# A change to a kernel

A Trainium2 kernel in raw Bass. Each change is traced through the code before it is run; then its result is given, and at the end why.

## The inputs

From the reference program:

~~~python
D_MODEL = 2048
BATCH = 1
SEQ = 256
DEPTH = 1
D_MIX = D_MODEL
D_SSD = D_MIX // 2
SSD_HEAD_DIM = 64
SSD_HEADS = D_SSD // SSD_HEAD_DIM
SSD_GROUPS = 2
SSD_HEADS_PER_GROUP = SSD_HEADS // SSD_GROUPS
SSD_STATE = 128
SSD_CONV = 5
SSD_CHUNK = 128
SSD_CONV_DIM = D_SSD + 2 * SSD_GROUPS * SSD_STATE
D_POOL = D_MIX - D_SSD
POOL_WINDOWS = (2, 4, 8, 16)
POOL_GROUPS = len(POOL_WINDOWS)
POOL_GROUP_DIM = D_POOL // POOL_GROUPS
D_IN_PROJ = D_SSD + SSD_CONV_DIM + 2 * SSD_HEADS + D_POOL
D_FF = 5632
FFN_CONV = 3
D_PLE = 256
EPS = 1e-6
F32 = jnp.float32
DEPTH_2 = 2
N_MIXERS = 2
N_FOX_LAYERS = (DEPTH_2 + 1) // 2
N_RET_LAYERS = DEPTH_2 // 2
FOX_HEAD_DIM = 128
FOX_HEADS = D_MODEL // FOX_HEAD_DIM
FOX_WIDTH = FOX_HEADS * FOX_HEAD_DIM
FOX_BLOCK = 128
FOX_IN_COLS = 4 * FOX_WIDTH + FOX_HEADS
RET_QK_DIM = 256
RET_HEADS = D_MODEL // RET_QK_DIM
RET_V_DIM = 2 * RET_QK_DIM
RET_QK_WIDTH = RET_HEADS * RET_QK_DIM
RET_V_WIDTH = RET_HEADS * RET_V_DIM
RET_CHUNK = 128
def setup_inputs(seed=0):
    out = dict(first_inputs(seed))
    for name, value in second_inputs(seed + 1).items():
        if name != "x":
            out[name + "_2"] = value
    return out
def setup_inputs(seed=0):
    import zlib
    import numpy as np
    out = dict(_drawn_inputs(seed))
    spreads = {}
    factors = {'mix_norm_pre': 2.675,
     'mix_norm_post': 3.727,
     'ssd_conv_b': 3.243,
     'ssd_norm': 5.015,
     'ffn_norm_pre': 3.505,
     'ffn_norm_post': 4.981,
     'ffn_conv_b': 5.13,
     'ple_norm_pre': 8.0,
     'ple_norm_post': 5.334,
     'fox_q_gain_2': 8.0,
     'fox_k_gain_2': 8.0,
     'ssd_d': 4.978}
    for name, (base, spread) in spreads.items():
        noise = np.random.default_rng([zlib.crc32(name.encode()), seed]).standard_normal(out[name].shape)
        drawn = base * np.exp(spread * noise) if base else spread * noise
        out[name] = __import__('jax').numpy.asarray(drawn.astype(out[name].dtype))
    for name, factor in factors.items():
        out[name] = (out[name] * factor).astype(out[name].dtype)
    return out
~~~

## The kernel

This version passes the check below. Parts that the changes do not touch are left out, as marked.

~~~python
from contextlib import ExitStack
import numpy as np
import concourse.bass as bass
from concourse import mybir
F32 = mybir.dt.float32
FR = mybir.dt.float32r
ALU = mybir.AluOpType
ACT = mybir.ActivationFunctionType
AX = mybir.AxisListType.X
T = 256
D = 2048
KT = D // 128
FF = 5632
FT = FF // 128
NRAW = 5
NHL = 5
AHEAD = 4
ALPHA = 4.0 ** 0.25
NEG = -1.0e30
PCOL = {}
_at = 0
for _name, _n in (("mix_pre", 16), ("mix_post", 16), ("ffn_pre", 16), ("ffn_post", 16), ("ple_pre", 16),
                  ("ple_post", 16), ("conv_w", 60), ("conv_b", 12), ("ssd_d", 8), ("ssd_norm", 8),
                  ("pool_scale", 8), ("fconv_w", 132), ("fconv_b", 44), ("q_gain", 1), ("k_gain", 1),
                  ("ln_g", 32), ("ln_b", 32), ("dt_bias", 32), ("a_log", 32), ("b_f", 16)):
    PCOL[_name] = _at
    _at += _n
# ... lines 28 to 34 stand in the diff
NCON = _at
def shape_constants():
    i = np.arange(128)
    up = (i[:, None] <= i[None, :]).astype(np.float32)
    lo = (i[:, None] >= i[None, :]).astype(np.float32)
# ... lines 40 to 52 stand in the diff
    t = np.arange(T)
    for g, k in enumerate((2, 4, 8, 16)):
        n = np.clip(t + k - k // 2, 0, T) - np.clip(t - k // 2, 0, T)
        cnt[g] = np.float32(1) / n.astype(np.float32)
    rcnt = np.broadcast_to(cnt.reshape(1, 4 * T), (128, 4 * T))
    lg = np.log1p(-np.exp2(-5.0 - np.arange(8, dtype=np.float64)))
    diff = (t[None, :] - t[:, None]).astype(np.float64)
    dec = np.where(diff[None] >= 0, np.exp(np.maximum(diff, 0)[None] * lg[:, None, None]), 0.0) / 16.0
    dec = np.concatenate([dec[:, 0:128, :], dec[:, 128:256, 128:256]], axis=2).astype(np.float32)
    return np.ascontiguousarray(con), np.ascontiguousarray(rcnt), np.ascontiguousarray(dec)
def weight_plan():
    plan = []
    def turned(name, col, ks, cols=256):
        return [(name, col, k0, n, cols) for k0, n in ks]
    full = [(k, 4) for k in range(0, 16, 4)]
    nat = [(k, 2) for k in range(0, 16, 2)]
    def two_first(name, ks, last):
        a, b = turned(name, 0, ks), turned(name, 256, ks)
        n = len(ks) - last
        out = a[:n] + b[:n] + a[n:] + b[n:]
        for c in range(512, D, 256):
            out += turned(name, c, ks)
        return out
    for c in (2048, 2304, 1024, 1280, 1536, 1792):
        plan += turned("w_in", c, full)
        if c == 1024:
            plan.append(("w_in", 2560, 0, 16, 32))
    for g in range(4):
        plan += turned("w_in", 2592 + 256 * g, full)
        if g > 1:
            plan.append((f"pool{g - 2}", 0, 0, 2, 256))
    for c in (0, 256, 512, 768):
        plan += turned("w_in", c, full)
        if c < 512:
            plan.append((f"pool{2 + c // 256}", 0, 0, 2, 256))
# ... lines 88 to 94 left out
    for c in range(0, D, 256):
        plan.append(("w_ple", c, 0, 2, 256))
    for c in range(0, D, 256):
        plan += turned("w_ple_gate", c, full)
    for g in range(4):
# ... lines 100 to 103 left out
        if g == 0:
            plan.append(("fox_w_in", 4 * D, 0, 16, 16))
# ... lines 106 to 123 left out
def block_kernel(nc, a, out):
# ... lines 125 to 129 left out
    with ExitStack() as ctx:
# ... lines 131 to 134 left out
        wlo = [sb(f"wlo{i}", [128, 1024], FR) for i in range(NHL)]
        hT = sb("hT", [128, KT, T])
        xa = sb("xa", [128, KT, 2 * T], FR)
        xb = sb("xb", [128, 24, 2 * T], FR)
        S1 = sb("S1", [128, 16, T])
        S2 = sb("S2", [128, 16, T])
        par = sb("par", [128, NPAR])
        con = sb("con", [128, NCON])
        X = sb("X", [128, 1632])
        rs = sb("rs", [128, T])
        rs2 = sb("rs2", [128, T])
        rsn = sb("rsn", [128, 2])
        acc = sb("acc", [128, T])
        sq = sb("sq", [128, 2, T])
        ev = sb("ev", [128, 6, T])
        sm = sb("sm", [128, 520])
        hot = sb("hot", [16, 16], FR)
        rows = sb("rows", [16, 2, 2 * T], FR)
        rowf = S2[0:16, 8:10, :]
        bank = [ctx.enter_context(nc.psum_tensor(f"bank{i}", [128, 512], F32)) for i in range(8)]
        def pc(name, j=0, n=1):
# ... lines 156 to 162 stand in the diff
        for i in range(NRAW):
            sems[f"raw{i}"] = ctx.enter_context(nc.semaphore(f"s_raw{i}"))
        queue = {n: [] for n in ("pe", "act", "dve", "pool", "sp")}
        count = dict.fromkeys(sems, 0)
        def put(engine, fn, waits, mark=True):
            if mark:
                count[engine] += 1
            queue[engine].append((waits, fn, engine if mark else None, 1))
            return (engine, count[engine])
        def dma(sem, dst, src, waits=()):
            count[sem] += 16
            queue["sp"].append((waits, lambda e: e.dma_start(dst, src), sem, 16))
            return (sem, count[sem])
        def pe(fn, *waits):
            return put("pe", fn, waits)
        def pe_(fn, *waits):
            return put("pe", fn, waits, False)
        def act(fn, *waits):
            return put("act", fn, waits)
        def dve(fn, *waits):
            return put("dve", fn, waits)
        def pool(fn, *waits):
            return put("pool", fn, waits)
        def mm(o, l, r, start, stop=False):
            return lambda e: e.matmul(o, l, r, start=start, stop=stop, skip_group_check=True)
        def tt(o, x, y, op):
            return lambda e: e.tensor_tensor(o, x, y, op)
        def stt(o, x, s, y, op0, op1):
            return lambda e: e.scalar_tensor_tensor(out=o, in0=x, scalar=s, in1=y, op0=op0, op1=op1)
        def ts(o, x, s1, s2, op0, op1=None):
            if op1 is None:
                return lambda e: e.tensor_scalar(o, x, s1, None, op0)
            return lambda e: e.tensor_scalar(o, x, s1, s2, op0, op1)
        def fn(o, x, f, **kw):
            return lambda e: e.activation(o, x, f, **kw)
# ... lines 198 to 202 left out
        def load_piece(i):
            name, col, k0, n, cols = plan[i]
            src = mats[name][k0 * 128:(k0 + n) * 128, col:col + cols].rearrange("(k p) c -> p k c", p=128)
            dst = raw[i % NRAW][:, 0:n * cols].rearrange("p (k c) -> p k c", c=cols)
            waits = split[i - NRAW] if i >= NRAW else ()
            landed[i] = dma(f"raw{i % NRAW}", dst, src, waits)
        def split_piece(i):
# ... lines 210 to 213 left out
            hi = act(fn(h, r, ACT.Copy), landed[i], *free)
            lo = dve(tt(l, r, f32(h), ALU.subtract), landed[i], hi, *free)
            split[i] = (hi, lo)
        state = {"load": 0, "split": 0, "use": 0, "late": 0}
        late = []
        def load_ahead(n=None):
            while state["load"] < min(state["split"] + NRAW if n is None else n, len(plan)):
                if state["load"] >= NRAW and split[state["load"] - NRAW] is None:
# ... lines 222 to 224 left out
        def ahead(n=None):
            for i in range(state["split"], min(state["use"] + AHEAD + 1 if n is None else n, len(plan))):
# ... lines 227 to 229 left out
        def later(n, f):
            state["late"] += 1
            late.append((state["use"] + n, state["late"], f))
# ... lines 233 to 246 left out
        def take(kind):
            base = 0 if kind == "w" else 4
            n = next(base + (turn[kind] + q) % 4 for q in range(4) if freed[base + (turn[kind] + q) % 4] is not None)
            turn[kind] = n - base + 1
            w = freed[n]
            freed[n] = None
            return n, w
        def give(n, *marks):
            freed[n] = marks
        open_banks = {}
        def use(operand, ready, done=None, first=True, last=True, one_half=False):
# ... lines 258 to 264 left out
            if first:
                open_banks[name, col] = [take("w") for _ in range(tiles)]
# ... lines 267 to 322 left out
        def turned(cols, done):
            def narrow_done(j, b, m):
# ... lines 325 to 328 left out
                def turn():
                    b, free = take("x")
                    for t in range(2):
                        m = pe(lambda e, t=t: e.transpose(bank[b][:, cols * t:cols * t + cols], y[:, 128 * t:128 * t + 128],
                                                          ident[0:cols, 0:cols]), m1, con_in, *free)
# ... lines 334 to 337 left out
        def split_tile(dst, x, *waits, scale=None):
            if scale is None:
                hi = act(fn(dst[:, 0:T], x, ACT.Copy), *waits)
                return dve(tt(dst[:, T:2 * T], x, f32(dst[:, 0:T]), ALU.subtract), hi, *waits)
            hi = act(fn(dst[:, 0:T], x, ACT.Copy, scale=scale), *waits)
            return dve(stt(dst[:, T:2 * T], x, scale, f32(dst[:, 0:T]), ALU.mult, ALU.subtract), hi, *waits)
        class Squares:
# ... lines 345 to 348 left out
            def add(self, x, *waits, last=False):
                s = Squares.n % 2
                Squares.n += 1
                m = act(fn(sq[:, s, :], x, ACT.Square), *waits, *Squares.sq_free[s])
                if last:
                    self.rest.append((s, m))
                    return m
                self.add_square(sq[:, s, :], m)
# ... lines 357 to 365 left out
        def root(dst, width, eps, mark, rest=()):
            b, free = take("x")
            m = pe(mm(bank[b][:, 0:T], ones, acc[:, :], True, not rest), mark, *free, con_in)
            last_acc[0] = (m,)
            for s, ready in rest:
                m = pe(mm(bank[b][:, 0:T], ones, sq[:, s, :], False, (s, ready) == rest[-1]), ready)
                Squares.sq_free[s] = (m,)
            return root_of(dst, b, m, width, eps)
        def root_of(dst, b, m, width, eps):
            m = act(fn(dst[:, :], bank[b][:, 0:T], ACT.Sqrt, scale=1.0 / width, bias=eps_ap(eps)), m, *rs_free[id(dst)], eps_in)
# ... lines 376 to 380 left out
        for q in range(4):
            x_in.append(dma(f"x{q}", hT[:, 4 * q:4 * q + 4, :], x_view[:, 4 * q:4 * q + 4, :]))
            load_ahead(q + 1)
        con_in = dma("con", con[:, :], a["con"])
        EPS = {1e-6: sm[:, 516:517], 1e-5: sm[:, 517:518], 128e-6: sm[:, 518:519]}
        def eps_ap(v):
            return EPS[v]
        dve(lambda e: e.memset(sm[:, 516:517], 1e-6))
        dve(lambda e: e.memset(sm[:, 518:519], 128e-6))
        eps_in = dve(lambda e: e.memset(sm[:, 517:518], 1e-5))
        xa_in = [None] * KT
        for j in range(KT):
            xa_in[j] = split_tile(xa[:, j, :], hT[:, j, :], x_in[j // 4], par_in, scale=pc("mix_pre", j))
            if j % 4 == 3:
                ahead(1 + j // 4)
        def squares_while(at, ready, factor):
            sqs = Squares(*last_acc[0])
            def two(j):
                def f():
                    for i in (j, j + 1):
                        at["sq"] = act(fn(S1[:, i, :], hT[:, i, :], ACT.Square), ready(i))
                        sqs.add_square(S1[:, i, :], at["sq"])
                return f
            later(1, lambda: steps(*[two(j) for j in range(0, KT, 2)], lambda: None, lambda: factor(sqs.mark)))
        hot_in = act(fn(hot[:, :], ident[0:16, 0:16], ACT.Copy), con_in)
        mix = {}
        def mix_factor(ready):
            b, free = take("x")
            for t in range(2):
                m = pe(mm(bank[b][:, t:t + 1], acc[:, 128 * t:128 * t + 128], ones[:, 0:1], True, True), ready, con_in, *free)
            m = act(fn(rsn[:, :], bank[b][:, 0:2], ACT.Sqrt, scale=1.0 / D, bias=eps_ap(1e-6)), m, eps_in)
            give(b, m)
            mix["rsn"] = dve(lambda e: e.reciprocal(rsn[:, :], rsn[:, :]), m)
            mix["rs"] = root(rs, D, 1e-6, ready)
        squares_while(mix, lambda j: x_in[j // 4], mix_factor)
        x_used = xa_in[KT - 1]
        hflat = hT[:, :, :].rearrange("p k t -> p (k t)")
        E = [hflat[:, 768 * i:768 * i + 768] for i in range(2)]
        W = [hflat[:, 1536 + 512 * i:1536 + 512 * i + 512] for i in range(2)]
        rcnt = hflat[:, 2560:3584]
        wt = [hflat[:, 3584 + 128 * i:3584 + 128 * i + 128] for i in range(4)]
        def load_counts():
            mix["rc"] = dma("rc", rcnt, a["rcnt"], (x_used, mix["sq"]))
        later(12, load_counts)
        cpad = [X[:, 272 * i:272 * i + 260] for i in range(2)] + [X[:, 550 + 272 * i:550 + 272 * i + 260] for i in range(2)]
# ... lines 426 to 432 stand in the diff
        def xready(k):
            return (xa_in[k],)
        def log1p_exp_neg_abs(z, w, t0, *waits):
            v = [sm[:, t0 + w * i:t0 + w * i + w] for i in range(5)]
            m = act(fn(v[0], z, ACT.Abs), *waits)
            m = act(fn(v[0], v[0], ACT.Exp, scale=-1.0), m)
            m1 = dve(ts(v[1], v[0], 1.0, None, ALU.add), m)
            m2 = act(fn(v[2], v[1], ACT.Ln), m1)
            m3 = dve(ts(v[3], v[1], 1.0, None, ALU.subtract), m1)
            m4 = dve(ts(v[4], v[3], 0.0, None, ALU.is_equal), m3)
            m5 = dve(tt(v[3], v[3], v[4], ALU.add), m4)
            m6 = dve(lambda e: e.reciprocal(v[3], v[3]), m5)
            m7 = dve(tt(v[2], v[2], v[3], ALU.mult), m6, m2)
            m8 = dve(tt(v[2], v[2], v[4], ALU.add), m7)
# ... lines 447 to 453 stand in the diff
            for t in range(2):
                m1 = dve(stt(dtv[:, 32 * t:32 * t + 32], bank[b][:, 32 * t:32 * t + 32], rsn[:, t:t + 1],
                             pc("dt_bias", 0, 32), ALU.mult, ALU.add), m, mix["rsn"], par_in)
            give(b, m1)
            r, m2 = log1p_exp_neg_abs(dtv, 64, 192, m1)
            m3 = dve(stt(dtv, dtv, 0.0, r, ALU.max, ALU.add), m2)
            ea = sm[:, 192:224]
            m4 = act(fn(ea, pc("a_log", 0, 32), ACT.Exp), m2, par_in)
            for t in range(2):
                m5 = dve(stt(da[:, 32 * t:32 * t + 32], dtv[:, 32 * t:32 * t + 32], -1.0, ea, ALU.mult, ALU.mult), m3, m4)
            ssd["dt"] = m5
            later(2, cums)
        def cums():
            up, lo = cc("tri_up"), cc("tri_lo")
            d0f, d0b, d1f, d1b = da[:, 0:16], da[:, 16:32], da[:, 32:48], da[:, 48:64]
            b, free = take("x")
            B = bank[b]
            pe_(mm(B[:, 0:16], up[:, 0:128], d0f, True), ssd["dt"], *free, con_in)
            pe_(mm(B[:, 16:32], lo[:, 128:256], d0b, False))
            pe_(mm(B[:, 16:32], ones, d1b, False))
# ... lines 474 to 482 stand in the diff
            pe_(mm(B[0:16, 128:256], d1f, up[:, 0:128], False))
            pe_(mm(B[0:16, 256:512], d1b, lo[:, 0:256], False))
            m = pe(mm(B[0:16, 256:384], d0b, lo[:, 128:256], False, True))
            m1 = act(fn(rowf[:, :, :].rearrange("p a t -> p (a t)"), B[0:16, :], ACT.Copy), m)
            give(b, m1)
            m2 = act(fn(rows[:, 0, :], rowf[:, :, :].rearrange("p a t -> p (a t)"), ACT.Copy), m1)
            ssd["rows"] = dve(tt(rows[:, 1, :], rowf[:, :, :].rearrange("p a t -> p (a t)"), f32(rows[:, 0, :]),
                                 ALU.subtract), m2)
        conv_in = [None] * 12
        cpad_free = [()] * 4
        def conv_done(c):
            raw_in, ys = [None, None], [None, None]
            lot = 2 if c == 10 else 0
            def done(j, b, m):
                p = cpad[lot + j]
                raw_in[j] = dve(halves(p[:, 2:258], bank[b]), m, *cpad_free[lot + j], pads_in)
                give(b, raw_in[j])
                if j == 1:
                    later({8: 7, 10: 4}.get(c, 1), lambda: steps(scaled, *parts, silu))
            def scaled():
                for j in range(2):
                    p = cpad[lot + j]
                    raw_in[j] = pool(tt(p[:, 2:258], p[:, 2:258], rs[:, :], ALU.mult), raw_in[j], mix["rs"])
            def taps(qs):
                if qs[0] == 0:
                    ys[:] = [ev_take() for j in range(2)]
                m = list(raw_in)
                for q in qs:
                    for j in range(2):
                        p, y, ch = cpad[lot + j], ys[j][1], c + j
                        if q == 0:
                            f = ts(y, p[:, 0:256], pc("conv_w", 5 * ch), pc("conv_b", ch), ALU.mult, ALU.add)
                            m[j] = dve(f, raw_in[j], *ys[j][2])
                        else:
                            f = stt(y, p[:, q:q + 256], pc("conv_w", 5 * ch + q), y, ALU.mult, ALU.add)
                            m[j] = dve(f, m[j])
                        cpad_free[lot + j] = (m[j],)
                raw_in[:] = m
            cuts = (0, 5) if c in (8, 10) else (0, 3, 5)
            parts = [lambda lo=lo, hi=hi: taps(range(lo, hi)) for lo, hi in zip(cuts, cuts[1:])]
            def silu():
                for j in range(2):
                    conv_in[c + j] = act(fn(S1[:, c + j, :], ys[j][1], ACT.Silu), raw_in[j])
# ... lines 526 to 538 stand in the diff
            for s in range(2):
                m = pe(lambda e, s=s: e.transpose(bank[b][:, 128 * s:128 * s + 128], S1[:, c, 128 * s:128 * s + 128], ident),
                       conv_in[c], con_in, *free)
            xnat_in[c] = act(fn(xnat[:, :, 128 * c:128 * c + 128], bank[b][:, 0:256].rearrange("p (s t) -> p s t", s=2),
                                ACT.Copy), m)
            give(b, xnat_in[c])
        E_free, W_free = [(), ()], [(), ()]
        wt_free = [()] * 4
        ybank = {}
        y_in = [None] * 8
        def head_decay(h):
            b, free = take("x")
            B = bank[b]
            hh = hot[:, h:h + 1].broadcast_to((16, 128))
            for d in range(2):
                pe_(mm(B[:, 256 * d:256 * d + 256], hh, rows[:, 0, 256 * d:256 * d + 256], d == 0), ssd["rows"], hot_in, *free)
                m = pe(mm(B[:, 256 * d:256 * d + 256], hh, rows[:, 1, 256 * d:256 * d + 256], False, d == 1))
            def args():
                head_args(h, b, m)
            later(1, args)
# ... lines 559 to 584 stand in the diff
            wt_free[2 * (h % 2)] = (p5,)
            w_in_[h] = p5
            later(2, lambda: head_out(h, p5))
        def head_out(h, ready):
            c = h // 2
            if h % 2 == 0:
                ybank[c] = take("x")
            b, free = ybank[c]
            w = W[h % 2]
            o = bank[b][64 * (h % 2):64 * (h % 2) + 64, 0:256]
            pe_(mm(o, xnat[:, 0, 64 * h:64 * h + 64], w[:, 0:256], True), ready, xnat_in[c], *free)
            m = pe(mm(o, xnat[:, 1, 64 * h:64 * h + 64], w[:, 256:512], False, True))
            W_free[h % 2] = (m,)
            if h % 2:
                y_in[c] = dve(stt(S1[:, c, :], S1[:, c, :], pc("ssd_d", c), bank[b][:, 0:256], ALU.mult, ALU.add), m, xnat_in[c])
                give(b, y_in[c])
        def heads(h):
            if h < 16:
                head_decay(h)
                later(2 + h % 2, lambda: heads(h + 1))
        for c, blk in ((8, 0), (10, 0), (0, 1), (2, 1), (4, 1), (6, 1)):
            block(4, xop, xready, conv_done(c))
# ... lines 607 to 614 stand in the diff
                if c == 0:
                    later(6, lambda: heads(0))
        mixed = [None, None]
        ub_free, up_free = [()], cpad_free[2:4]
        xb_in = [None] * 22
        def pool_done(g):
            win = (2, 4, 8, 16)[g]
            def done(j, b, m):
                p = upad[j]
                m1 = dve(halves(p[:, 8:264], bank[b]), m, pads_in, *up_free[j])
                give(b, m1)
                m2 = pool(tt(p[:, 8:264], p[:, 8:264], rs[:, :], ALU.mult), m1, mix["rs"])
                src, step, k = p, 1, 0
                width = 272
                while step < win:
                    dst = ubuf[k % 2]
                    width -= step
                    m2 = pool(tt(dst[:, 0:width], src[:, 0:width], src[:, step:step + width], ALU.add), m2, *ub_free[0])
                    src, step, k = dst, 2 * step, k + 1
                o = 8 - win // 2
                n, y, free = ev_take()
                m2 = pool(tt(y, src[:, o:o + 256], rcnt[:, 256 * g:256 * g + 256], ALU.mult), m2, mix["rc"], *free)
# ... lines 637 to 646 left out
        def pool_out(g):
            def done(j, b, m):
# ... lines 649 to 653 left out
                def part():
                    xb_in[kt] = split_tile(xb[:, kt, :], y, m1, par_in, scale=pc("pool_scale", 2 * g + j))
# ... lines 656 to 660 left out
        def z_done(c):
            def done(j, b, m):
# ... lines 663 to 665 left out
                m2 = pool(tt(y, y, rs[:, :], ALU.mult), m1, mix["rs"])
# ... lines 667 to 670 left out
                def gated():
                    if y_in[ch] is None:
# ... lines 673 to 675 left out
                    m4 = pool(tt(S1[:, ch, :], S1[:, ch, :], y, ALU.mult), m3, y_in[ch])
                    ev_free[n] = (m4,)
                    grp = ch // 4
                    if ch % 4 == 0:
                        ssd["sq"] = Squares(*last_acc[0])
                    ssd["sq"].add(S1[:, ch, :], m4)
                    if ch % 4 == 3:
                        later(1, lambda: normed(grp, ssd["sq"].mark))
                def normed(grp, mark):
                    k = root(rs2, 512, 1e-6, mark)
                    def part(qs):
                        def f():
                            k1 = [dve(stt(S1[:, q, :], S1[:, q, :], pc("ssd_norm", q), rs2[:, :], ALU.mult, ALU.mult), k)
                                  for q in qs]
                            rs_free[id(rs2)] = (k1[-1],)
                            for q, m in zip(qs, k1):
                                xb_in[q] = split_tile(xb[:, q, :], S1[:, q, :], m)
# ... lines 693 to 710 left out
        def sum_squares_done(j, b, m):
            sqs, waits = mixer["sqs"], mixer["end"]
            if j >= KT - 2:
                read = sqs.add(bank[b][:, 0:T], m, last=True)
                give(b, dve(lambda e: e.tensor_copy(S1[:, j, :], bank[b][:, 0:T]), read, *waits))
                return
            m1 = dve(halves(S1[:, j, :], bank[b]), m, *waits)
            give(b, m1)
            sqs.add(S1[:, j, :], m1)
# ... lines 720 to 729 left out
        def residual(sqs, post, pre, in_use, *waits, between=()):
# ... lines 731 to 735 left out
            def finish(j):
                if pre:
                    hi = act(fn(xa[:, j, 0:T], hT[:, j, :], ACT.Copy, scale=pc(pre, j)), hm[j], *in_use)
                    xa_in[j] = dve(stt(xa[:, j, T:2 * T], hT[:, j, :], pc(pre, j), f32(xa[:, j, 0:T]), ALU.mult,
                                       ALU.subtract), hi, *in_use)
                else:
                    hi = act(fn(xa[:, j, 0:T], hT[:, j, :], ACT.Copy), hm[j], *in_use)
                    xa_in[j] = dve(tt(xa[:, j, T:2 * T], hT[:, j, :], f32(xa[:, j, 0:T]), ALU.subtract), hi, *in_use)
            add = [dve, dve] + [pool] * (KT - 2)
            for j in range(KT):
                t[j] = dve(stt(S1[:, j, :], S1[:, j, :], pc(post, j), rs2[:, :], ALU.mult, ALU.mult), r1)
                hm[j] = add[j](tt(hT[:, j, :], hT[:, j, :], S1[:, j, :], ALU.add), t[j], *waits)
# ... lines 748 to 771 left out
        def gate_done(f):
            got = [None, None]
            def done(j, b, m):
                s = (f + j) % 4
                got[j] = dve(halves(gpad[s][:, 1:257], bank[b]), m, gp_in, *gp_free[s])
                give(b, got[j])
                if j == 1:
                    later(7 if f == 0 else 2, lambda: steps(scaled, taps, gelu))
            def scaled():
                for j in range(2):
                    p = gpad[(f + j) % 4]
                    got[j] = pool(tt(p[:, 1:257], p[:, 1:257], rs[:, :], ALU.mult), got[j], rs_at["rs"])
            def taps():
                for q in range(3):
                    for j in range(2):
# ... lines 787 to 789 left out
                        if q == 0:
                            got[j] = dve(ts(y, p[:, 0:256], pc("fconv_w", 3 * ch), pc("fconv_b", ch), ALU.mult, ALU.add),
                                         got[j], *gb_free[s])
                        else:
                            got[j] = dve(stt(y, p[:, q:q + 256], pc("fconv_w", 3 * ch + q), y, ALU.mult, ALU.add), got[j])
                        gp_free[s] = (got[j],)
            def gelu():
                for j in range(2):
                    y = gbuf[(f + j) % 4]
                    g_in[f + j] = act(fn(y, y, ACT.Gelu_apprx_tanh), got[j])
            return done
        def val_done(f, free):
            def done(j, b, m):
# ... lines 803 to 814 left out
                def high():
                    at["hi"] = act(fn(x[:, 0:T], v, ACT.Copy), at["m"], *free)
                def low():
                    xb_in[ch % 22] = dve(tt(x[:, T:2 * T], v, f32(x[:, 0:T]), ALU.subtract), at["hi"])
# ... lines 819 to 824 left out
        def ff_done(half, *waits):
            def done(j, b, m):
                sqs = ffd["sqs"]
                if half == 0:
                    give(b, dve(halves(S1[:, j, :], bank[b]), m, *waits))
                    return
                if j >= KT - 2:
                    m2 = dve(tt(S1[:, j, :], S1[:, j, :], bank[b][:, 0:T], ALU.add), m)
                    give(b, m2)
                    sqs.add(S1[:, j, :], m2, last=True)
# ... lines 835 to 838 left out
                m2 = pool(tt(S1[:, j, :], S1[:, j, :], y, ALU.add), m1)
                ev_free[n] = (m2,)
                sqs.add(S1[:, j, :], m2)
# ... lines 842 to 862 left out
        def ple_done(c):
            def done(j, b, m):
                pw_in[c + j] = act(fn(S2[:, c + j, :], bank[b][:, 0:T], ACT.Copy), m, *up_end)
# ... lines 866 to 874 left out
        def pgate_done(c):
            def done(j, b, m):
# ... lines 877 to 889 left out
                def gated():
                    m4 = dve(tt(S1[:, c + j, :], y, S2[:, c + j, :], ALU.mult), at["y"], pw_in[c + j], *s1_done)
                    ev_free[n] = (m4,)
                    at["m"] = m4
                def square():
                    ple_sqs.add(S1[:, c + j, :], at["m"], last=c + j >= KT - 2)
# ... lines 896 to 902 left out
        q_t = [S1[:, i, :] for i in range(4)]
        k_t = [S1[:, 4 + i, :] for i in range(4)]
        g_t = [S1[:, 8 + i, :] for i in range(4)]
        v_t = S1[:, 12:16, :].rearrange("p k t -> p (k t)").rearrange("p (s c) -> p s c", s=2)
        P = [X[:, 384 * i:384 * i + 384] for i in range(2)]
        PT = [X[:, 768 + 384 * i:768 + 384 * i + 384] for i in range(2)]
        cn = sm[:, 0:32]
        fz = sm[:, 32:64]
        fox = {}
        s1_end = (("pool", count["pool"]), ("dve", count["dve"]))
        def f_done(b, m):
# ... lines 914 to 917 left out
            m3 = dve(stt(fz, fz, 0.0, r, ALU.min, ALU.subtract), m2)
            def cum():
                up = cc("tri_up")
                b, free = take("x")
                B = bank[b]
                pe_(mm(B[:, 0:16], up[:, 0:128], fz[:, 0:16], True), m3, *free)
                pe_(mm(B[:, 16:32], ones, fz[:, 0:16], False))
                m = pe(mm(B[:, 16:32], up[:, 0:128], fz[:, 16:32], False, True))
                fox["c"] = dve(lambda e: e.tensor_copy(cn, B[:, 0:32]), m)
                give(b, fox["c"])
                b, free = take("x")
                B2 = bank[b]
                pe_(mm(B2[0:16, 0:256], fz[:, 0:16], up[:, 0:256], True), *free)
                m = pe(mm(B2[0:16, 128:256], fz[:, 16:32], up[:, 0:128], False, True))
                m1 = dve(ts(rowf[:, 0, :], B2[0:16, 0:256], -1.0, None, ALU.mult), m)
                give(b, m1)
                m2 = act(fn(rows[:, 0, 0:256], rowf[:, 0, :], ACT.Copy), m1)
# ... lines 935 to 941 left out
        def v_done(j, b, m):
            v_in[j] = act(fn(v_t[:, j, :], bank[b][:, :], ACT.Copy), m, *[x for f in v_free for x in f])
# ... lines 944 to 956 left out
        gains = sm[:, 519:520]
        gains_in = dve(tt(gains, pc("q_gain"), pc("k_gain"), ALU.mult))
        qf = [sm[:, 360 + 2 * i:362 + 2 * i] for i in range(4)]
        qf_in = [None] * 4
        def q_done(i):
            def done(j, b, m):
# ... lines 963 to 966 left out
                def square():
                    at["sq"] = act(fn(sq[:, j, :], d, ACT.Square), q_in[i + j], *Squares.sq_free[j])
                def total():
                    at["b"], free = take("x")
                    for t in range(2):
                        m = pe(mm(bank[at["b"]][:, t:t + 1], sq[:, j, 128 * t:128 * t + 128], ones[:, 0:1], True, True),
                               at["sq"], *free)
                    at["sum"] = m
                    Squares.sq_free[j] = (m,)
                def norm():
                    m4 = act(fn(qf[i + j], bank[at["b"]][:, 0:2], ACT.Sqrt, bias=eps_ap(128e-6)), at["sum"],
# ... lines 978 to 983 left out
        def k_done(i, after):
            def done(j, b, m):
# ... lines 986 to 990 left out
                def square():
                    at["sq"] = act(fn(sq[:, j, :], d, ACT.Square), m1, *Squares.sq_free[j])
                def total():
                    at["b"], free = take("x")
                    at["sum"] = pe(mm(bank[at["b"]][:, 0:T], ones, sq[:, j, :], True, True), at["sq"], *free)
                    Squares.sq_free[j] = (at["sum"],)
                def norm():
                    m4 = act(fn(r, bank[at["b"]][:, 0:T], ACT.Sqrt, scale=1.0 / 128, bias=eps_ap(1e-6)), at["sum"], *rr_free[j])
                    give(at["b"], m4)
                    m5 = dve(lambda e: e.reciprocal(r, r), m4)
                    k_in[i + j] = dve(stt(d, d, gains, r, ALU.mult, ALU.mult), m5, gains_in)
# ... lines 1002 to 1006 left out
        def attend(g, i, free_b):
            h = 4 * g + i
            w = h % 2
            def scores():
                b, free = take("x")
# ... lines 1012 to 1017 left out
                b2, free2 = take("x")
# ... lines 1019 to 1021 left out
                r0 = act(fn(PT[w][:, 0:256], B2[:, 0:256], ACT.Copy), m2, *PT_free[w])
# ... lines 1023 to 1025 left out
            def soft(b, m, r0, at):
                B = bank[b]
                p = P[w]
                mask = cc("mask_qk")
                stat = sm[:, 400 + 8 * w:408 + 8 * w]
                a0 = dve(stt(p[:, 0:128], B[:, 0:128], qf[i][:, 0:1], PT[w][:, 0:128], ALU.mult, ALU.add), m, r0, qf_in[i], *P_free[w])
                a1 = dve(stt(p[:, 128:384], B[:, 128:384], qf[i][:, 1:2], PT[w][:, 0:256], ALU.mult, ALU.add), m)
                qf_free[i] = (a1,)
                give(b, a1)
                a0 = dve(stt(p[:, 0:128], p[:, 0:128], cn[:, h:h + 1], mask[:, 128:256], ALU.add, ALU.add), a0, fox["c"])
                a1 = dve(stt(p[:, 128:384], p[:, 128:384], cn[:, 16 + h:17 + h], mask, ALU.add, ALU.add), a1)
# ... lines 1037 to 1039 left out
            def expo(a2, a3):
                p = P[w]
                stat = sm[:, 400 + 8 * w:408 + 8 * w]
                x0 = act(fn(p[:, 0:128], p[:, 0:128], ACT.Exp, bias=stat[:, 0:1], accum_out=stat[:, 2:3]), a2)
                x1 = act(fn(p[:, 128:384], p[:, 128:384], ACT.Exp, bias=stat[:, 1:2], accum_out=stat[:, 3:4]), a3)
                later(1, lambda: scaled(x0, x1))
            def scaled(x0, x1):
                p = P[w]
                stat = sm[:, 400 + 8 * w:408 + 8 * w]
                z = dve(lambda e: e.reciprocal(stat[:, 4:6], stat[:, 2:4]), x1)
                dve(ts(p[:, 0:128], p[:, 0:128], stat[:, 4:5], None, ALU.mult), z, x0)
                z = dve(ts(p[:, 128:384], p[:, 128:384], stat[:, 5:6], None, ALU.mult), z)
                st_free[w] = (z,)
                later(1, lambda: turn_p(z))
            def turn_p(ready):
                b, free = take("x")
                B = bank[b]
                for n in range(3):
                    m = pe(lambda e, n=n: e.transpose(B[:, 128 * n:128 * n + 128], P[w][:, 128 * n:128 * n + 128], ident),
                           ready, *free)
                P_free[w] = (m,)
                t = act(fn(PT[w][:, 0:384], B[:, 0:384], ACT.Copy), m)
                give(b, t)
                later(1, lambda: values(t))
            def values(ready):
                b, free = take("x")
# ... lines 1066 to 1095 left out
        def add_done(j, b, m):
# ... lines 1097 to 1102 left out
            y2[j] = dve(stt(S2[:, j, :], hT[:, j, :], ALPHA, y, ALU.mult, ALU.add), m1)
# ... lines 1104 to 1117 left out
        def shift():
            b, free = take("x")
            m = pe(mm(bank[b][:, 0:T], ones, acc[:, :], True, True), lnq["sum"], *free)
            lnq["shift"] = act(fn(rs[:, :], bank[b][:, 0:T], ACT.Copy, scale=1.0 / (128 * EARLY)), m, *rs_free[id(rs)])
            give(b, lnq["shift"])
            lnq["sq"] = Squares(m)
# ... lines 1124 to 1130 left out
            def last_two():
                for j in range(KT - 2, KT):
                    if lnq["layer"] == 0:
                        lnq[j] = dve(stt(S2[:, j, :], hT[:, j, :], ALPHA, rs[:, :], ALU.mult, ALU.subtract), lnq["shift"])
                    else:
                        lnq[j] = dve(tt(S2[:, j, :], S1[:, j, :], rs[:, :], ALU.subtract), lnq["shift"])
# ... lines 1137 to 1139 left out
        def squared(j):
            if j >= KT - 2:
                lnq["sq"].add(S2[:, j, :], lnq[j], last=True)
            else:
                m = act(fn(S1[:, j, :], S2[:, j, :], ACT.Square), lnq[j], *lnq["free"])
                lnq["sq"].add_square(S1[:, j, :], m)
# ... lines 1146 to 1158 left out
        def layer_norm(layer, finish):
            b, free = take("x")
            q, free2 = take("x")
            for j in range(EARLY, KT):
                if j == KT - 1:
                    k = pe(mm(bank[q][:, 0:T], ones, acc[:, :], True), lnq["sq"].mark, *free2)
                m = pe(mm(bank[b][:, 0:T], ones, S2[:, j, :], j == EARLY, j == KT - 1), lnq[j], *free)
            last_acc[0] = (k,)
            for s, ready in lnq["sq"].rest:
                k = pe(mm(bank[q][:, 0:T], ones, sq[:, s, :], False, s == lnq["sq"].rest[-1][0]), ready)
                Squares.sq_free[s] = (k,)
            mu = act(fn(rs[:, :], bank[b][:, 0:T], ACT.Copy, scale=1.0 / D), m, lnq[KT - 1])
            mu2 = act(fn(acc[:, :], rs[:, :], ACT.Square), mu, k)
            give(b, mu)
            var = dve(stt(rs2[:, :], bank[q][:, 0:T], 1.0 / D, acc[:, :], ALU.mult, ALU.subtract), mu2, *rs_free[id(rs2)])
            give(q, var)
            root = act(fn(rs2[:, :], rs2[:, :], ACT.Sqrt, bias=eps_ap(1e-5)), var)
            last_acc[0] = (var,)
            root = dve(lambda e: e.reciprocal(rs2[:, :], rs2[:, :]), root)
            cent = [pool(tt(S2[:, j, :], S2[:, j, :], rs[:, :], ALU.subtract), mu) for j in range(KT)]
            for j in range(KT + 1):
                if j < KT:
                    k1 = dve(stt(S2[:, j, :], S2[:, j, :], pc("ln_g", 16 * layer + j), rs2[:, :], ALU.mult, ALU.mult), root,
# ... lines 1182 to 1189 left out
        def to_operand(j, m):
            hi_in[j] = act(fn(xa[:, j, 0:T], S2[:, j, :], ACT.Identity, bias=pc("ln_b", j)), m, proj_end)
        def low(j):
            xa_in[j] = dve(stt(xa[:, j, T:2 * T], S2[:, j, :], pc("ln_b", j), f32(xa[:, j, 0:T]), ALU.add, ALU.subtract),
                           hi_in[j], proj_end)
        layer_norm(0, to_operand)
        hT_in = [pool(ts(hT[:, j, :], S2[:, j, :], pc("ln_b", j), None, ALU.add), hi_in[j], par_in) for j in range(KT)]
# ... lines 1197 to 1210 left out
        cos, sin = cc("cos"), cc("sin")
        pair = {}
        def rv_done(j, b, m):
            rv_in[j] = act(fn(rv[:, j, :], bank[b][:, :], ACT.Copy), m, *rv_free[0])
# ... lines 1215 to 1225 left out
        def rot_done(dst, got, after=None):
            def done(j, b, m):
# ... lines 1228 to 1233 left out
                (n1, t1, a1), (n2, t2, a2) = pair[0], pair[1]
                u1, u2 = ev[:, 4, :], ev[:, 5, :]
                x1 = pool(tt(u1, t2, sin, ALU.mult), a2, *rr_free[0])
                x2 = pool(tt(u2, t1, sin, ALU.mult), a1, *rr_free[1])
                def rest():
                    y1 = dve(tt(dst[0], t1, cos, ALU.mult), a1, *rqk_free[0])
                    y2_ = dve(tt(dst[1], t2, cos, ALU.mult), a2)
                    got[0] = dve(tt(dst[0], dst[0], u1, ALU.subtract), y1, x1)
                    got[1] = dve(tt(dst[1], dst[1], u2, ALU.add), y2_, x2)
                    rr_free[0], rr_free[1] = (got[0],), (got[1],)
# ... lines 1244 to 1249 left out
        def retain(h, free_b):
            w = h % 2
            def scores():
                b, free = take("x")
# ... lines 1254 to 1262 left out
            def values(ready):
                o_in = []
                for q in range(2):
                    b, free = take("x")
# ... lines 1267 to 1272 left out
                    k = act(fn(R[:, 12 + 2 * q:14 + 2 * q, :].rearrange("p k t -> p (k t)"), B[:, :], ACT.Copy), m, *ro_free[0])
# ... lines 1274 to 1283 left out
            def norm(k, o_in):
                b, free = take("x")
                m = pe(mm(bank[b][:, 0:T], ones, acc[:, :], True, True), k, *free)
                last_acc[0] = (m,)
                mu = act(fn(rs[:, :], bank[b][:, 0:T], ACT.Copy, scale=1.0 / 512), m, *rs_free[id(rs)])
                give(b, mu)
                later(1, lambda: centre(mu, o_in))
            def centre(mu, o_in):
                cent = [dve(tt(ro[j], ro[j], rs[:, :], ALU.subtract), mu, o_in[j]) for j in range(4)]
# ... lines 1293 to 1315 left out
        def ret_done(half, *waits):
            def done(j, b, m):
# ... lines 1318 to 1323 left out
                if half == 0:
                    ev_free[n] = (dve(stt(S1[:, j, :], hT[:, j, :], ALPHA, y, ALU.mult, ALU.add), m1, *waits),)
                    return
                y2[j] = dve(tt(S2[:, j, :], S1[:, j, :], y, ALU.add), m1, *lnq["heads"])
# ... lines 1328 to 1347 left out
        def store(j, m):
            m = act(fn(hT[:, j, :], S2[:, j, :], ACT.Identity, bias=pc("ln_b", 16 + j)), m)
# ... lines 1350 to 1383 left out
def kernel(**inputs):
# ... lines 1385 to 1395 left out
    packed = {
# ... lines 1397 to 1402 left out
        "ln_g": _np.hstack([col(x["ln_gain_2"][i]) for i in range(2)]),
        "ln_b": _np.hstack([col(x["ln_bias_2"][i]) for i in range(2)]),
# ... lines 1405 to 1407 left out
    arrays = {
        "xT": _np.ascontiguousarray(x["x"][0].T), "pT": _np.ascontiguousarray(x["p"][0, 0].T),
        "par": _np.ascontiguousarray(_np.hstack([packed[k] for k in PCOL])), "con": con, "rcnt": rcnt, "dec": dec,
# ... lines 1411 to 1421 left out
    out = nc.dram_tensor("out_0", (2048, 256), _mybir.dt.float32, kind="ExternalOutput").ap()
# ... lines 1423 to 1425 left out
~~~

## The check

Each version is built for the chip and then run in the instruction-level simulator with its race detector on. The run must end, and the outputs must be finite and agree with the reference within bounds. A version can fail by a data race, a semaphore race, a deadlock, NaN or inf, wrong values, a read of memory that it has not written, or a refusal by the build. The simulator fills memory that was never written with NaN and refuses most reads of bytes that still belong to an earlier tile. The race detector takes semaphore waits and drains, with what follows from them, as order. Queue order serves between TensorE's matmuls and transposes, except in the row-tile case below; on another engine it does not order a compute instruction's write after an earlier compute instruction's read, whatever the distance. It also counts as data races, when nothing orders them, two engines on one PSUM bank and 32-partition quadrant, reads included; two matmuls from different row tiles of one tiling mode into one bank and quadrant; and two Pool instructions in which different Q7 cores both read or both write the same 16 partitions, the cores being counted from each operand's start partition. A wait on an engine's compute instruction covers its earlier compute instructions. Most reads of SBUF or PSUM bytes last written under another tensor's name are refused, padding included.

## Change 1, to the kernel above

~~~diff
--- before.py
+++ after.py
@@ -28,7 +28,7 @@
 NPAR = _at
 CCOL = {}
 _at = 0
-for _name, _n in (("ident", 128), ("ones", 128), ("tri_up", 256), ("tri_lo", 256), ("mask_e", 768),
+for _name, _n in (("ident", 128), ("ones", 128), ("tri_up", 256), ("tri_lo", 256),
                   ("mask_qk", 256), ("cos", 256), ("sin", 256)):
     CCOL[_name] = _at
     _at += _n
@@ -40,13 +40,11 @@
     one = np.ones((128, 128), np.float32)
     zero = np.zeros((128, 128), np.float32)
     neg = np.float32(NEG)
-    mu = np.where(up > 0, np.float32(0), neg)
     ml = np.where(lo > 0, np.float32(0), neg)
     inv = (np.float32(10000.0) ** (-np.arange(0, 256, 2, dtype=np.float32) / np.float32(256))).astype(np.float32)
     ang = (inv[:, None] * np.arange(T, dtype=np.float32)[None, :]).astype(np.float32)
     parts = {"ident": np.eye(128, dtype=np.float32), "ones": one, "tri_up": np.hstack([up, one]),
-             "tri_lo": np.hstack([one, lo]), "mask_e": np.hstack([mu, zero, mu, ml, zero, ml]),
-             "mask_qk": np.hstack([zero, ml]), "cos": np.cos(ang).astype(np.float32),
+             "tri_lo": np.hstack([one, lo]), "mask_qk": np.hstack([zero, ml]), "cos": np.cos(ang).astype(np.float32),
              "sin": np.sin(ang).astype(np.float32)}
     con = np.hstack([parts[k] for k in CCOL]).astype(np.float32)
     cnt = np.zeros((4, T), np.float32)
@@ -156,7 +154,7 @@
             return par[:, PCOL[name] + j:PCOL[name] + j + n]
         def cc(name, lo=0, hi=None):
             return con[:, CCOL[name] + lo:CCOL[name] + (hi if hi is not None else dict(
-                ident=128, ones=128, tri_up=256, tri_lo=256, mask_e=768, mask_qk=256, cos=256, sin=256)[name])]
+                ident=128, ones=128, tri_up=256, tri_lo=256, mask_qk=256, cos=256, sin=256)[name])]
         ident, ones = cc("ident"), cc("ones")
         sems = {n: ctx.enter_context(nc.semaphore("s_" + n)) for n in ("pe", "act", "dve", "pool", "par", "con", "x", "x0", "x1", "x2", "x3", "dec0",
                                                                       "dec1", "rc", "p", "out")}
@@ -426,7 +424,7 @@
         upad = [X[:, 544 + 272 * i:544 + 272 * i + 272] for i in range(2)]
         ubuf = [X[:, 1088 + 272 * i:1088 + 272 * i + 272] for i in range(2)]
         xnat = S2[:, 0:8, :].rearrange("p k t -> p (k t)").rearrange("p (s c) -> p s c", s=2)
-        cb = S1[:, 12:16, :].rearrange("p (g s) t -> p g s t", g=2)
+        cbm = [S1[:, 12:15, :].rearrange("p k t -> p (k t)"), S1[:, 8:11, :].rearrange("p k t -> p (k t)")]
         pads_in = pool(lambda e: e.memset(X[:, 0:1632], 0.0))
         def xop(k):
             return xa[:, k, :]
@@ -447,7 +445,7 @@
             m9 = dve(tt(v[2], v[2], v[0], ALU.mult), m8)
             return v[2], m9
         dtv = sm[:, 0:64]
-        nA = sm[:, 64:128]
+        A = sm[:, 64:128]
         da = sm[:, 128:192]
         ssd = {}
         def dt_done(b, m):
@@ -474,9 +472,9 @@
             pe_(mm(B[:, 32:48], ones, d0f, False))
             pe_(mm(B[:, 32:48], up[:, 0:128], d1f, False))
             m = pe(mm(B[:, 48:64], lo[:, 128:256], d1b, False, True))
-            m = dve(ts(nA, B[:, 0:64], -1.0, None, ALU.mult), m)
+            m = dve(lambda e, B=B: e.tensor_copy(A, B[:, 0:64]), m)
             give(b, m)
-            ssd["nA"] = m
+            ssd["A"] = m
             b, free = take("x")
             B = bank[b]
             pe_(mm(B[0:16, 0:256], d0f, up[:, 0:256], True), *free)
@@ -526,13 +524,24 @@
                     ev_free[ys[j][0]] = (conv_in[c + j],)
             return done
         cb_in = [None, None]
-        def make_cb(g):
-            b, free = take("x")
-            for s in range(2):
-                m = pe(mm(bank[b][:, 256 * s:256 * s + 256], S1[:, 8 + g, 128 * s:128 * s + 128], S1[:, 10 + g, :], True, True),
-                       conv_in[8 + g], conv_in[10 + g], *free)
-            cb_in[g] = act(fn(cb[:, g, :, :].rearrange("p s t -> p (s t)"), bank[b][:, :], ACT.Copy), m)
-            give(b, cb_in[g])
+        def make_cb():
+            got = []
+            for g in range(2):
+                b, free = take("x")
+                for s in range(2):
+                    m = pe(mm(bank[b][:, 256 * s:256 * s + 256], S1[:, 8 + g, 128 * s:128 * s + 128], S1[:, 10 + g, :], True,
+                              True), conv_in[8 + g], conv_in[10 + g], *free)
+                got.append((b, m))
+            later(1, lambda: mask_cb(got))
+        def mask_cb(got):
+            up, lo = cc("tri_up")[:, 0:128], cc("tri_lo")[:, 128:256]
+            for g in range(2):
+                b, m = got[g]
+                for n, (src, mask) in enumerate(((0, up), (128, None), (384, up), (0, lo), (256, None), (384, lo))):
+                    o, c = cbm[g][:, 128 * n:128 * n + 128], bank[b][:, src:src + 128]
+                    f = (lambda e, o=o, c=c: e.tensor_copy(o, c)) if mask is None else tt(o, c, mask, ALU.mult)
+                    cb_in[g] = dve(f, got[1][1], con_in)
+                give(b, cb_in[g])
         xnat_in = [None] * 8
         def make_xnat(c):
             b, free = take("x")
@@ -559,26 +568,25 @@
         def head_args(h, b, m):
             B = bank[b]
             e_ = E[h % 2]
-            mask = cc("mask_e")
             for lo, hi, src, n in ((0, 256, 0, h), (256, 384, 128, 32 + h), (384, 512, 256, 16 + h), (512, 768, 256, 48 + h)):
-                k = dve(stt(e_[:, lo:hi], B[:, src:src + hi - lo], nA[:, n:n + 1], mask[:, lo:hi], ALU.add, ALU.add),
-                        m, ssd["nA"], x_used, mix["sq"], *E_free[h % 2])
+                k = act(fn(e_[:, lo:hi], B[:, src:src + hi - lo], ACT.Relu, scale=-1.0, bias=A[:, n:n + 1]),
+                        m, ssd["A"], x_used, mix["sq"], *E_free[h % 2])
             give(b, k)
             later(1, lambda: head_exp(h, k))
         def head_exp(h, k):
-            k = act(fn(E[h % 2], E[h % 2], ACT.Exp), k)
+            k = act(fn(E[h % 2], E[h % 2], ACT.Exp, scale=-1.0), k)
             later(1, lambda: head_w(h, k))
         w_in_ = [None] * 16
         def head_w(h, k):
             e_ = E[h % 2]
             g, w = h // 8, W[h % 2]
-            c0, c1 = cb[:, g, 0, :], cb[:, g, 1, :]
+            c = cbm[g]
             t0, t1 = wt[2 * (h % 2)], wt[2 * (h % 2) + 1]
             f = W_free[h % 2]
-            p0 = dve(stt(w[:, 0:256], e_[:, 0:256], dtv[:, h:h + 1], c0, ALU.mult, ALU.mult), k, cb_in[g], *f)
-            p1 = dve(stt(w[:, 256:512], e_[:, 512:768], dtv[:, 48 + h:49 + h], c1, ALU.mult, ALU.mult), k)
-            p2 = dve(stt(t0, e_[:, 384:512], dtv[:, 16 + h:17 + h], c0[:, 0:128], ALU.mult, ALU.mult), k, *wt_free[2 * (h % 2)])
-            p3 = dve(stt(t1, e_[:, 256:384], dtv[:, 32 + h:33 + h], c1[:, 128:256], ALU.mult, ALU.mult), k)
+            p0 = dve(stt(w[:, 0:256], e_[:, 0:256], dtv[:, h:h + 1], c[:, 0:256], ALU.mult, ALU.mult), k, cb_in[g], *f)
+            p1 = dve(stt(w[:, 256:512], e_[:, 512:768], dtv[:, 48 + h:49 + h], c[:, 512:768], ALU.mult, ALU.mult), k)
+            p2 = dve(stt(t0, e_[:, 384:512], dtv[:, 16 + h:17 + h], c[:, 384:512], ALU.mult, ALU.mult), k, *wt_free[2 * (h % 2)])
+            p3 = dve(stt(t1, e_[:, 256:384], dtv[:, 32 + h:33 + h], c[:, 256:384], ALU.mult, ALU.mult), k)
             E_free[h % 2] = (p3,)
             p4 = dve(tt(w[:, 0:128], w[:, 0:128], t0, ALU.add), p0, p2)
             p5 = dve(tt(w[:, 384:512], w[:, 384:512], t1, ALU.add), p1, p3)
@@ -607,8 +615,7 @@
             if c == 0:
                 use(xop, xready, turned(32, dt_done))
             if blk == 0 and c == 10:
-                later(7, lambda: make_cb(0))
-                later(7, lambda: make_cb(1))
+                later(7, make_cb)
             if blk:
                 for j in range(2):
                     later(5 + j, lambda c=c, j=j: make_xnat(c + j))
~~~

### Trace

1. Hunks in the diff's order.
- `CCOL`, `shape_constants`, `cc`: drop the 768 columns of `mask_e` and the array `mu`.
- `cb` (`S1[:, 12:16]`) becomes `cbm`, two 768-wide views, `S1[:, 12:15]` and `S1[:, 8:11]`.
- `nA` becomes `A`, the same columns `sm[:, 64:128]`, copied without the -1; `ssd["A"]` replaces `ssd["nA"]`.
- `make_cb` handles both groups and holds two "x" banks; a new `mask_cb` one step later does twelve DVE operations out of them.
- `head_args` moves from DVE to ACT as Relu with scale -1 and bias `A`; `head_exp` gains scale -1.
- `head_w` indexes `cbm[g]`; the block loop schedules a single `make_cb`.

2. Constants. `con` is stacked over `CCOL`'s keys, and both dictionaries lose the same key. `zero`, `ml` and `neg` still feed `mask_qk`. `mask_cb` takes `cc("tri_up")[:, 0:128]`, which is `up` in `hstack([up, one])`, and `cc("tri_lo")[:, 128:256]`, which is `lo` in `hstack([one, lo])`. SBUF use shrinks. Lines left out could still name `mask_e`, `cb` or `nA`; no printed line does.

3. Do the six blocks of `mask_cb` match what `head_w` multiplies? The matmul gives rows s and columns t, with bank columns 0:256 for s block 0 and 256:512 for s block 1.
- n=0, source 0, `up`: s ≤ t, forward diagonal of block 0.
- n=1, source 128, bare: s in block 0, t in block 1, forward.
- n=2, source 384, `up`: forward diagonal of block 1.
- n=3, source 0, `lo`: backward diagonal of block 0.
- n=4, source 256, bare: s in block 1, t in block 0, backward.
- n=5, source 384, `lo`: backward diagonal of block 1.
The E columns are 0:256 (forward, `h`), 256:384 (`32 + h`, row source 128), 384:512 (`16 + h`, source 256) and 512:768 (`48 + h`, source 256). `head_w` pairs `c[:, 0:256]`, `c[:, 512:768]`, `c[:, 384:512]` and `c[:, 256:384]` with the same E ranges and the same `dtv` columns as before. The old mask order mu, zero, mu, ml, zero, ml agrees block for block.

4. Is the exponent the same? Before it was B - A + mask. Now Relu(-B + A) followed by Exp(-x) gives exp(min(B - A, 0)). `da` is -dt·exp(a_log), never positive. Forward, for t ≥ s, the inclusive sum at t minus that at s is ≤ 0. Backward, for s ≥ t, the sum from the end at t minus that at s is ≤ 0. So the clamp touches only rounding on kept entries. On masked entries exp is at most 1, and it multiplies an exact zero in `cbm`, so no infinity can meet that zero. Values hold.

5. Operand legality. `tt(o, c, mask, ALU.mult)` has one PSUM input and one SBUF input on DVE, and the output is SBUF fp32. The Trainium skill's PSUM page allows at most one PSUM tensor input for a VectorE instruction; that is kept. Relu on ACT reads PSUM, writes SBUF and takes a `[128, 1]` pointer bias; the skill's ScalarE page gives `func(scale * in + bias)` with such a bias. All operands start at partition 0, so no quadrants differ.

6. `cbm[1]` lies over S1 8, 9 and 10, which are the stationary operands (8, 9) and a moving one (10) of `make_cb`. Could group 0's or group 1's write come before a matmul's read? PE order is g=0 s=0, s=1, then g=1 s=0, s=1. Every DVE operation waits `got[1][1]`, the mark of the very last, and a wait covers earlier instructions of that engine. Both groups' reads are finished. `cb_in[g] = dve(f, got[1][1], con_in)` closes it. The ACT Silu writes of S1 8 to 11 precede those matmuls through `conv_in[8 + g], conv_in[10 + g]`.

7. Earlier users of S1 12 to 14 are `squares_while`'s Square outputs. The accumulation into `acc` ends in `sqs.mark`, which leads to `root` and `mix["rs"]`, which the `scaled` pool operations wait on, then taps, `conv_in`, PE and so `mask_cb`. Ordered transitively. Later writers are `sum_squares_done`, whose matmuls take xb tiles derived from `y_in`, hence from every head. `make_xnat` and `y_in` use S1 0 to 7 only, so S1 8 to 10 stay untouched while heads 8 to 15 read them.

8. Scheduling counts. Block 10 ends at use u. Its convolution steps run at about u+4, u+5 and u+6 (`scaled`, one `parts` entry, `silu`); `make_cb` runs at u+7, as before, and `mask_cb` at u+8. Block 0 takes four uses and the dt piece one, so `heads(0)` comes at about u+11. `cb_in[0]` and `cb_in[1]` are both set before head 0's `head_w`.

9. Can `take("x")` run out with two banks held between u+7 and u+8? "x" has four banks. Printed takers near that span are the dt turn and `cums`; `cums` gives its bank back before its second take, so at most one more is held per chain, three or four in all with none waiting beyond. `make_xnat` and `ybank` come later. The body of `turned` is partly left out, though its bank goes to `dt_done`, which gives it back with `give(b, m1)`. Waits name only instructions already queued, so no cycle can form.

10. The engine move of `head_args`. All four ACT reads of the bank wait `m`, `ssd["A"]`, `x_used`, `mix["sq"]` and `E_free`. `x_used` is the last DVE split of hT, which itself waited on the ACT half. For head 2, slot 0: `E_free[0] = (p3,)`, the last DVE read of E, and it covers p0 to p2. `head_exp` waits `k`, the fourth Relu, which covers the first three even though ACT reads back what it wrote. `give(b, k)` now hands the bank on with an ACT mark, after its only reading engine. Head 15 behaves alike on slot 1.

11. `head_w`: p0 waits `k`, `cb_in[g]` and `W_free`; p1 to p3 follow it on the blocked DVE queue. `cb_in[g]` is group g's last DVE operation and so covers all six blocks, a same-engine read with a real wait. The lambdas bind `o` and `c` as defaults, and `B=B` protects `cums` from its second `B`. `A` is bound late, but no printed line rebinds it.

12. Weighing. No fault is found in the printed lines. The riskiest access is DVE overwriting S1 8 to 10 while PE may still read them, closed by the wait on `got[1][1]`. Remaining doubt lies in lines left out that might use an old name or hold an "x" bank. The forecast is a pass.

Verdict before the run: it passes the check (chance of passing: 91 in 100).

### Result

The version passed the check.

## Why change 1 passed

A near version failed with a data race:

~~~text
PsumBankConflict: PSUM bank conflict (core 0): DVE READ(bank6) and the earlier PE WRITE(bank6) both use PSUM bank 6, partitions 0-31, and nothing orders them: the earlier instruction is PE instruction #291 and engine DVE is only synchronized with PE instructions through #287.
Prior Instruction I-2866 :  PE Matmult out=[dt.float32@bank6_set+256:[[512, 16], [1, 128]]] in=[dt.float32@con_set+640:[[1536, 128], [1, 128]], dt.float32@sm_set+144:[[520, 128], [1, 16]]] start_tensor_calc=False stop_tensor_calc=True tile_size=(128, 32) tile_position=(0, 0)  update:S[s_pe]++1
[cut]
~~~

From that version to this one:

~~~diff
--- before.py
+++ after.py
@@ -473,5 +473,5 @@
             pe_(mm(B[:, 32:48], up[:, 0:128], d1f, False))
             m = pe(mm(B[:, 48:64], lo[:, 128:256], d1b, False, True))
-            m = dve(lambda e: e.tensor_copy(A, B[:, 0:64]), m)
+            m = dve(lambda e, B=B: e.tensor_copy(A, B[:, 0:64]), m)
             give(b, m)
             ssd["A"] = m
~~~

The easiest place to break is the copy of `A` in `cums`. `put` stores the function with its waits in `queue`, and it is called later. Between the two, `B = bank[b]` names the second bank. `lambda e, B=B: e.tensor_copy(A, B[:, 0:64])` fixes the first bank when the line is traced; the old `ts(nA, B[:, 0:64], ...)` did so because its arguments are evaluated at the call.

The near version drops only `B=B`. Its DVE copy then reads the second bank, bank6, while its wait is still the first group's last matmul. The message fits: DVE is synchronized through PE #287, and the write is #291, the fourth of the four printed matmuls of the second group; its operands, con+640 and sm+144, are `lo[:, 128:256]` and `d0b`. The deciding rule is Python's late binding, from the code. That two engines may not use one PSUM bank and quadrant unordered is in the message and in the Trainium skill's PSUM page, so that version could raise the collision error on a chip, and it would copy the wrong bank in any case (not run there).

The other exposed access, `cbm[1]` over S1 8 to 10, holds because every operation of `mask_cb` waits `got[1][1]`, the last of the four matmuls that read those tiles.

The trace in hindsight. The forecast was right. Step 11 names the deciding line: "`B=B` protects `cums` from its second `B`", which the near version's run confirms. Step 6 closes the S1 8 to 10 overlap correctly. Steps 3 and 4 recount right: six blocks, matching rows and `dtv` columns, and the clamp is harmless because masked entries meet an exact zero.

Step 12 ranks the S1 overwrite as riskiest and leaves the binding of `B` out.

Steps 8 and 9 rest on lines left out (what runs the entries of `late`, `block`, part of `turned`), and step 9's "three or four in all" is an estimate. Step 2 leaves open unseen uses of the old names. The pass settles these doubts for the build and simulator.

To carry over. When a builder that traces operands at once is replaced by a stored lambda, check whether any name the lambda uses is rebound before it is called; if it is, the access moves to another bank while its waits stay behind.
